# A change to a kernel

A Trainium2 kernel in raw Bass. Each change is traced through the code before it is run; then its result is given, and at the end why.

## The inputs

From the reference program:

~~~python
D_MODEL = 2048
BATCH = 1
SEQ = 256
DEPTH = 1
DEC_BATCH = 8
DEC_SEQ = 4
PAST_LEN = 2048
PAGE_SIZE = 128
MIX_A = D_MODEL // 2
MIX_B = D_MODEL - MIX_A
A_HEAD = 64
A_HEADS = MIX_A // A_HEAD
A_DECAY_RANK = 64
A_ICL_RANK = 64
A_GATE_RANK = 128
A_GN_EPS = A_HEAD * 1e-5
B_HEADS = 4
B_DV = MIX_B // B_HEADS
B_DQK = B_DV // 2
B_CONV = 4
B_CHUNK = 64
PEER_HEADS = 8
PEER_NKEYS = 128
PEER_NEXP = PEER_NKEYS * PEER_NKEYS
PEER_DKEY = 256
PEER_TOPK = 16
PEER_BLOCK = 128
NORM_EPS = 1e-6
A_SHIFT_COLS = 3 * MIX_A + A_DECAY_RANK + A_ICL_RANK + A_GATE_RANK
B_QK_COLS = 2 * B_HEADS * B_DQK
B_REST_COLS = 2 * MIX_B + 2 * B_HEADS
N_IN = A_SHIFT_COLS + B_QK_COLS + B_REST_COLS
A_SPLITS = (MIX_A, 2 * MIX_A, 3 * MIX_A, 3 * MIX_A + A_DECAY_RANK, 3 * MIX_A + A_DECAY_RANK + A_ICL_RANK)
B_SPLITS = (MIX_B, 2 * MIX_B, 2 * MIX_B + B_HEADS)
kernel_name = 'hybrid_rwkv7_mlstm_peer_step'
~~~

The reference program's inputs, by name, type and shape:

~~~text
x_prompt: float32 [1, 256, 2048]
x_sample: float32 [8, 4, 2048]
c_prompt: float32 [1, 2048]
c_sample: float32 [8, 2048]
state_rwkv_shift: float32 [1, 8, 3328]
state_rwkv_wkv: float32 [1, 8, 16, 64, 64]
state_mlstm_conv: float32 [1, 8, 3, 1024]
state_mlstm_C: float32 [1, 8, 4, 128, 256]
state_mlstm_n: float32 [1, 8, 4, 128]
state_mlstm_m: float32 [1, 8, 4]
w_ada: float32 [1, 2048, 12288]
b_ada: float32 [1, 12288]
norm_mix_g: float32 [1, 2048]
w_in: float32 [1, 2048, 6408]
a_mu: float32 [1, 3328]
a_w0: float32 [1, 1024]
a_w2: float32 [1, 64, 1024]
a_a0: float32 [1, 1024]
a_a2: float32 [1, 64, 1024]
a_g2: float32 [1, 128, 1024]
a_kk: float32 [1, 1024]
a_ka: float32 [1, 1024]
a_rk: float32 [1, 16, 64]
a_lnw: float32 [1, 1024]
a_lnb: float32 [1, 1024]
b_conv_w: float32 [1, 4, 1024]
b_conv_b: float32 [1, 1024]
b_ig_bias: float32 [1, 4]
b_fg_bias: float32 [1, 4]
b_norm_g: float32 [1, 1024]
w_out: float32 [1, 2048, 2048]
norm_ffn_g: float32 [1, 2048]
peer_wq: float32 [1, 2048, 2048]
peer_keys: float32 [1, 2, 8, 128, 128]
peer_u: float32 [1, 16384, 2048]
peer_v: float32 [1, 16384, 2048]
w_ada_final: float32 [2048, 4096]
b_ada_final: float32 [4096]
norm_final_g: float32 [2048]
~~~

## The kernel

This version passes the check below. Parts that the changes do not touch are left out, as marked.

~~~python
import math
from contextlib import ExitStack
import numpy as np
import concourse.bass as bass
from concourse import mybir
F32 = mybir.dt.float32
F32R = mybir.dt.float32r
U32 = mybir.dt.uint32
ALU = mybir.AluOpType
ACT = mybir.ActivationFunctionType
AX = mybir.AxisListType
P = 128
D = 2048
KT = D // P
TP, NB, TS = 256, 8, 4
SM = NB * TS
N = TP + SM
NS = NB + 1
MIX = D // 2
MT = MIX // P
AH, AHD = 16, 64
SHIFT = 3 * MIX + 256
AT = SHIFT // P
# ... lines 24 to 32 left out
    at, out = 0, {}
# ... lines 34 to 38 left out
LEVELS = 6
# ... lines 40 to 42 left out
PRM, PRM_N = columns([
# ... lines 44 to 46 left out
ARENA = 53208
RING_SLOTS = 4
M_CST0 = 0
M_MODS = M_CST0 + CST0_N
# ... lines 51 to 54 left out
M_SILC = M_CST1 + (CST1_N + 7) // 8 * 8
AUX, AUX_N = columns([("n0", NB * BH), ("m0", NB), ("conv", MT * NB * 3), ("shift", AT * NB), ("wg", KT * 36),
                      ("w2", MIX), ("a2", MIX), ("g2", MIX)])
M_AUX = M_SILC + KT * 32
# ... lines 59 to 61 left out
M_Q = M_H + KT * N
# ... lines 63 to 80 left out
def constants():
# ... lines 82 to 84 left out
        at, n = cols[name]
# ... lines 86 to 115 left out
    at, n = CST1["sel"]
# ... lines 117 to 122 left out
    fold = np.zeros((P, 4 * NS))
# ... lines 124 to 136 left out
def build(nc, T):
    ctx = ExitStack()
    with ctx:
        kept = ctx.enter_context(nc.sbuf_tensor("kept", [P, M_BASE], F32))
        staged = ctx.enter_context(nc.sbuf_tensor("staged", [P, ARENA - M_BASE], F32))
        ps = [ctx.enter_context(nc.psum_tensor(f"bank{i}", [P, 512], F32)) for i in range(8)]
        sems = {}
        def S(name):
            if name not in sems:
                sems[name] = ctx.enter_context(nc.semaphore(name))
            return sems[name]
        def words(at, *dims, rows=P, first=0):
            mem, at = (kept, at) if at < M_BASE else (staged, at - M_BASE)
            v = mem[first:first + rows, at:at + math.prod(dims)]
            if len(dims) > 1:
                names = "abcd"[:len(dims)]
                v = v.rearrange(f"p ({' '.join(names)}) -> p {' '.join(names)}", **dict(zip(names[1:], dims[1:])))
            return v
        def cst0(name, rows=P):
            return words(M_CST0 + CST0[name][0], CST0[name][1], rows=rows)
        def cst1(name, *dims, rows=P):
            return words(M_CST1 + CST1[name][0], *(dims or (CST1[name][1],)), rows=rows)
        def prm(name, i=None, n=1, rows=P, first=0):
            at, size = PRM[name]
            return words(M_PRM + at + (i or 0), n if i is not None else size, rows=rows, first=first)
        def aux(name, *dims, rows=P):
            return words(M_AUX + AUX[name][0], *(dims or (AUX[name][1],)), rows=rows)
        def over(v, axis, n):
            v = v.unsqueeze(axis)
            return v.broadcast_to([n if i == axis else d for i, d in enumerate(v.shape)])
        ident, ones, iota = cst0("ident"), cst0("ones"), cst0("iota")
        blk = cst1("blk")
        mods = words(M_MODS, 8, KT, NS)
        SH_A, SC_A, G_A, SH_C, SC_C, G_C, SH_F, SC_F = range(8)
# ... lines 171 to 176 stand in the diff
        xsq = words(M_Q + KT * N, KT, N)
        rms = words(M_Q + 2 * KT * N, 2, N)
        gain = words(M_Q + 2 * KT * N + 2 * N, KT, NS)
        craw = words(M_Q + 2 * KT * N + 2 * N + KT * NS, KT, NS)
        csig = words(M_Q + 2 * KT * N + 2 * N + 2 * KT * NS, KT, NS)
        q0 = M_Q
        ZQW = TP + 3 + NB * 7
        ZQS = ZQW + 5
        zq = words(q0, 2, ZQS)
# ... lines 186 to 197 left out
        ZXW = TP + 1 + NB * 5
        zx = words(q4, 2, ZXW + 1)
        zd = words(q4 + 2 * (ZXW + 1), 2, ZXW + 1)
        q5 = M_Q + (q4 + 4 * (ZXW + 1) - M_Q + 7) // 8 * 8
# ... lines 202 to 224 left out
        za = ARENA - (2 * MT + 2) * N
# ... lines 226 to 316 left out
        def parts(name, at, *dims):
            t = nc.alloc_sbuf_tensor_at(name, [P, math.prod(dims)], F32R, offset=base + 4 * at)[:, :]
            if len(dims) > 1:
                names = "abcd"[:len(dims)]
                t = t.rearrange(f"p ({' '.join(names)}) -> p {' '.join(names)}", **dict(zip(names[1:], dims[1:])))
            return t
        ring_lo = parts("ring_lo", M_RING, RING_SLOTS, D)
        hi_front = [parts("hi_front0", q5, D), parts("hi_front1", M_ADAS, D)]
# ... lines 325 to 331 stand in the diff
        def samp(v):
            names = " ".join("xyz"[:len(v.shape) - 2])
            return v[..., TP:N].rearrange(f"p {names} (b t) -> p {names} b t", t=TS)
        ADA_TILES, Z_TILES = KT, 2 * AT - 2
# ... lines 336 to 342 stand in the diff
        segments = [("u", 0), ("u", 1), ("v", 0), ("u", 2), ("v", 1), ("u", 3), ("v", 2), ("v", 3)]
        n_end = n_p + len(segments) * SEG
        landed = [S(f"slot{i}_landed") for i in range(RING_SLOTS)]
# ... lines 346 to 379 left out
        def t_sums(it, level, q, e):
            last = level == LEVELS - 1
            return (4 * (LEVELS - 2) + 2) * it + 4 * (level - 1) + (q if last else 2 * q + e) + 1
# ... lines 383 to 385 left out
        GRAMS, MASKS, X_SUMS = 8 * PAIRS, LEVELS * PAIRS, 2 * LEVELS * PAIRS
# ... lines 387 to 399 stand in the diff
        def _(sp):
            def load(n, src, i=0, wait=True):
                if wait:
                    sp.wait_ge(used, i * RING_SLOTS + (n - RING_SLOTS + 1))
                sp.dma_start(ring[n % RING_SLOTS], src).then_inc(landed[n % RING_SLOTS], 16)
            def ada(j):
                part = ada_order[j]
                w, at = (T["w_ada"], part * D) if part < 6 else (T["w_adaf"], (part - 6) * D)
                for b in range(4):
                    for q in range(4):
                        n = ada_tile(j, b) + q
                        src = w[q * 512:(q + 1) * 512, at + b * 512:at + (b + 1) * 512]
                        if n >= RING_SLOTS:
                            sp.wait_ge(used, n - RING_SLOTS + 1)
                        sp.dma_start(ring[n % RING_SLOTS].rearrange("p (k c) -> p k c", k=4),
                                     src.rearrange("(k p) c -> p k c", p=P)).then_inc(landed[n % RING_SLOTS], 16)
            def tiles(n, src, count, at=0):
                with sp.Fori(0, count // RING_SLOTS) as i:
                    for j in range(RING_SLOTS):
                        load(n + j, src[bass.ds(i * RING_SLOTS + (at + j), 1)].rearrange("o p c -> (o p) c"), i)
            def load_gates(q, i, slot):
# ... lines 421 to 433 stand in the diff
            v_dram = T["peer_v"].rearrange("(a b) d -> b a d", b=NK)
            for s, (what, q) in enumerate(segments):
                n0 = n_p + s * SEG
                if s == 3:
                    for slot in range(2):
                        sp.wait_ge(S(f"gates_stored{slot}"), 16 * (2 * GATE_BODIES + 1))
# ... lines 440 to 448 left out
                else:
                    for half in range(2):
                        with sp.Fori(0, SEG // 16) as i:
                            for j in range(8):
# ... lines 453 to 455 left out
                                sp.wait_ge(used, i * 8 + (n - RING_SLOTS + 1))
# ... lines 457 to 460 left out
            sp.wait_ge(S("y_done"), 1)
            for b in range(4):
                sp.wait_ge(S("y_done_act"), 2 * b + 2)
                sp.wait_ge(S("y_done_pool"), 2 * b + 2)
                sp.dma_start(T["y"][:, 4 * b:4 * b + 4], yn[:, 4 * b:4 * b + 4]).then_inc(S("y_stored"), 16)
            sp.wait_ge(S("y_stored"), 64)
        @block.gpsimd
        def _(pool):
            for name, count in (("z_free", 2), ("zq_free", 2), ("zx_free", 2), ("out_free", 2), ("q_free", 2),
                                ("hot_done", 3), ("gelu_done", 4), ("gates_copied", 3), ("gates_stored0", 16),
                                ("gates_stored1", 16), ("g_mul", 3), ("x1_squared", 1), ("gates_applied", 2)):
                pool.sem_inc(S(name), count)
            def store_c(h):
                pool.wait_ge(S("upd_used"), (h + 1) * NS)
                pool.dma_start(T["c_s"][h], cring[:, h % 2]).then_inc(S(f"c_stored{h % 2}"), 16)
                pool.dma_start(T["c_p"][h], c_out[:, h % 2]).then_inc(S(f"cp_stored{h % 2}"), 16)
            def lo(n, i=0):
                for c in range(2):
                    cols = slice(c * D // 2, (c + 1) * D // 2)
                    pool.wait_ge(S("hi_ready"), i * 8 + (2 * dense_index(n) + c + 1))
                    pool.tensor_tensor(ring_lo[:, n % RING_SLOTS, cols], ring[n % RING_SLOTS][:, cols],
                                       hi_slot(n)[:, cols].bitcast(F32), ALU.subtract).then_inc(S("lo_ready"), 1)
# ... lines 483 to 507 left out
            for p in range(PAIRS):
# ... lines 509 to 524 left out
                if p == 0:
                    pool.wait_ge(S("rk_made"), 2)
                    pool.tensor_tensor(k, k, over(prm("rk"), 2, N), ALU.mult).then_inc(S("rk_ready"), 1)
            pool.wait_ge(S("y_sum"), CH - 2)
            pool.dma_start(wkv_s, T["wkv0"]).then_inc(S("wkv_landed"), 16)
# ... lines 530 to 534 left out
            pool.tensor_tensor(vm, over(vtok_s2, 2, NB), over(over(cst1("seq"), 1, 4), 3, AHD), ALU.mult).then_inc(S("vm_ready"), 1)
            pool.wait_ge(S("state_step"), CH)
            pool.dma_start(T["wkv_p"], state).then_inc(S("wkv_stored"), 16)
            pool.wait_ge(S("wkv_new"), MT)
            pool.dma_start(T["wkv_s"], wkv_s).then_inc(S("wkv_stored"), 16)
            pool.wait_ge(S("wkv_stored"), 32)
            pool.wait_ge(S("gated"), MT)
            pool.dma_start(x1, T["x"]).then_inc(S("reloaded"), 16)
            pool.dma_start(keys, T["keys"]).then_inc(S("reloaded"), 16)
# ... lines 544 to 549 left out
            for kt in H2_POOL:
                h2_kt = h2[:, kt, 0:TP]
                pool.wait_ge(S("xn_ready"), xn_made(kt))
                pool.tensor_scalar(h2_kt, h2_kt, mods[:, SH_C, kt, 0:1], None, ALU.add).then_inc(S("pool_shift"), 1)
# ... lines 554 to 566 left out
        def _(pe):
            def matmul(out, lhsT, rhs, start=True, stop=True):
                return pe.matmul(out, lhsT, rhs, start=start, stop=stop)
            def turn(out, in_):
                return pe.transpose(out, in_, ident[0:in_.shape[0], 0:in_.shape[0]])
            def norm_sum(sq, first, bank, parts, step=0):
                for kt in range(parts):
                    if kt == 0 or step:
                        pe.wait_ge(S("squares"), first + kt * step)
                    mm = matmul(ps[bank][:, 0:N], ones, sq[:, kt, :], kt == 0, kt == parts - 1)
# ... lines 577 to 584 stand in the diff
            def ada_step(j, quarter, q):
# ... lines 586 to 593 stand in the diff
                for i in range(4):
                    for g in range(4):
                        mm = matmul(out[32 * g:32 * g + 32, 0:P], silc[:, 4 * q + i, :],
# ... lines 597 to 615 stand in the diff
                        if kt % 4 == 0:
                            pe.wait_ge(S("act_split"), SPLIT_BASE["h2"] + 1 + sum(t < kt + 4 for t in H2_DVE))
                            pe.wait_ge(S("pool_split"), sum(t < kt + 4 for t in H2_POOL))
                    elif split and kt % SPLITS[split][0] == 0:
                        pe.wait_ge(S("act_split"), SPLIT_BASE[split] + SPLITS[split][1] * (kt // SPLITS[split][0] + 1))
                    cols = slice(kt * P, (kt + 1) * P)
                    for e, (w, a) in enumerate(((w_hi, hi), (w_hi, lo), (w_lo, hi))):
                        mm = matmul(ps[bank][:, 0:N], w[:, cols], a[:, kt, :], kt == 0 and e == 0,
                                    kt == KT - 1 and e == 2)
                mm.then_inc(used, 1)
            def turn_picks(b):
                w = P if b < 2 else SM
# ... lines 628 to 634 stand in the diff
            norm_sum(xsq, 1, 0, KT)
            def shift_turn(b):
                pe.wait_ge(S("ada_copied"), 4 + b + 1)
                if b:
                    pe.wait_ge(S("mods_raw"), 1 + b)
                matmul(ps[3][:, b * 4 * NS:(b + 1) * 4 * NS], adas[:, b * P:(b + 1) * P], cst1("fold")
                       ).then_inc(S("ada_turned"), 1)
# ... lines 642 to 652 left out
                    if b and q == 3:
                        gate_part(b - 1)
# ... lines 655 to 668 stand in the diff
            pe.wait_ge(S("exp_done"), 2)
            for u in range(2 * BH):
# ... lines 671 to 673 left out
                matmul(ps[2 + u % 2][:, 0:N], cst1("sel", BH, P, rows=BH)[:, h, :],
# ... lines 675 to 677 left out
            pe.wait_ge(S("z_free"), 52)
# ... lines 679 to 705 left out
            for h in range(BH):
# ... lines 707 to 732 left out
                for u in range(NS):
# ... lines 734 to 737 left out
                        mm = matmul(out, kwm[:, u, :], vtok_s[:, h, :])
                    else:
# ... lines 740 to 747 stand in the diff
                pe.wait_ge(S("hsq_ready"), h + 1)
                pe.wait_ge(S("upd_used"), h * NS + NS - 1)
# ... lines 750 to 756 stand in the diff
            for f in range(MT):
                for q, w in enumerate((aux("w2"), aux("a2"))):
# ... lines 759 to 769 left out
            for i, f in enumerate(HEAD_ORDER):
                if i >= 4:
                    pe.wait_ge(S("kk_done"), i - 3)
                matmul(ps[head_bank(f)][:, 0:N], cst1("sel")[head_rows(f), (f % 4) * P:(f % 4 + 1) * P],
                       words(M_AUX, N, rows=8, first=head_rows(f).start)).then_inc(S("kk_spread"), 1)
# ... lines 775 to 777 left out
            for p in range(PAIRS):
# ... lines 779 to 824 left out
                for i in range(LEVELS):
# ... lines 826 to 840 left out
                    for q in range(2):
                        if i:
                            pe.wait_ge(S("x_copied"), x_copies(p, i, q))
# ... lines 844 to 850 stand in the diff
                    for h in range(4 * g, 4 * g + 4):
# ... lines 852 to 1084 left out
            def v_tile(n, i, first, last, taken, gelus=None):
# ... lines 1086 to 1092 left out
                for dt, e in turns:
# ... lines 1094 to 1099 left out
                    cols = slice((e * 8 + dt) * P, (e * 8 + dt + 1) * P)
# ... lines 1101 to 1133 left out
        def _(act):
# ... lines 1135 to 1138 left out
            def copy(out, in_):
                return act.activation(out, in_, ACT.Copy)
            def root(out, in_, scale, bias):
                return act.activation(out, in_, ACT.Sqrt, bias=bias, scale=scale)
            def norm_root(roots, c, bank):
                act.wait_ge(S("square_sum"), c)
                root(roots[:, 0, :], ps[bank][:, 0:N], 1.0 / D, eps).then_inc(S("norm_root"), 1)
            def ada_take(j, quarter):
                act.wait_ge(used, ada_tile(j, quarter) + 4)
                copy(adas[:, quarter * P:(quarter + 1) * P], ada_bank(j, quarter)[:, 0:P]).then_inc(S("ada_copied"), 1)
            def ada_store(j):
# ... lines 1150 to 1165 stand in the diff
                    act.wait_ge(used, i * 4 + (n - 1))
                for c in range(2):
                    cols = slice(c * D // 2, (c + 1) * D // 2)
                    copy(hi_slot(n)[:, cols], ring[n % RING_SLOTS][:, cols]).then_inc(S("hi_ready"), 1)
            def split_hi(src, dst, half, name):
                copy(dst[:, half * 8:(half + 1) * 8], src[:, half * 8:(half + 1) * 8]).then_inc(S("act_hi"), 1)
            act.dma_start(craw, T["c"]).then_inc(S("cond_in"), 16)
            act.dma_start(words(M_PRM, PRM_N), T["prm"]).then_inc(S("const_in"), 16)
            act.dma_start(words(M_CST0, CST0_N), T["cst0"]).then_inc(S("const_in"), 16)
            act.dma_start(words(M_CST1, CST1_N), T["cst1"]).then_inc(S("const_in"), 16)
            for half in range(2):
                act.dma_start(xT[:, half * 8:(half + 1) * 8], T["x"][:, half * 8:(half + 1) * 8]).then_inc(S("const_in"), 16)
# ... lines 1178 to 1183 left out
            activate(csig, craw, ACT.Sigmoid).then_inc(S("cond_sig"), 1)
# ... lines 1185 to 1192 left out
            copy(wg_hi, aux("wg", KT, 36)).then_inc(S("act_hi"), 1)
            for b in range(4):
                if b == 3:
                    hi(n_z)
                if b == 0:
                    ada_store(0)
                ada_take(1, b)
                kts = slice(4 * b, 4 * b + 4)
# ... lines 1201 to 1218 stand in the diff
                    copy(zq[:, j % 2, 3:TP + 3], ps[j % 2][:, 0:TP])
                    copy(zqs[:, j % 2, :, 3:7], ps[j % 2][:, TP:N].rearrange("p (b t) -> p b t", t=TS)).then_inc(S("z_free"), 1)
                    copy(zqs[:, j % 2, :, 0:3],
                         conv0[:, bass.ds(i * 4 + j, 1)].rearrange("p o b t -> p (o b) t")).then_inc(S("zq_full"), 1)
                    act.wait_ge(S("conv_ready"), i * 4 + (j + 1))
# ... lines 1224 to 1234 stand in the diff
                             ACT.Sigmoid).then_inc(S("z_free"), 1)
            act.wait_ge(S("exp_arg"), 1)
# ... lines 1237 to 1243 left out
            shift0 = aux("shift", AT, NB)
            def take_z(i, j, n):
                act.wait_ge(used, i * 4 + (n_z + 24 + n + 1))
                if n < 24:
                    hi(n_z + 24 + n + 2, i)
                act.wait_ge(S("zx_free"), i * 4 + (n + 1))
                copy(zx[:, j % 2, 1:TP + 1], ps[j % 2][:, 0:TP])
# ... lines 1251 to 1257 stand in the diff
                take_z(0, j, 24 + j)
            act.wait_ge(S("zx_free"), AT + 2)
            activate(low[0:64, 0, :], low[0:64, 0, :], ACT.Tanh)
            activate(low[:, 1, :], low[:, 1, :], ACT.Sigmoid).then_inc(S("low_ready"), 1)
            for u in range(2 * BH):
                act.wait_ge(S("bc_ready"), u + 1)
                copy(bc[:, u // BH, u % BH, :], ps[2 + u % 2][:, 0:N]).then_inc(S("bc_done"), 1)
# ... lines 1265 to 1273 left out
            for h in range(BH):
                act.wait_ge(S("num_used"), h + 1)
# ... lines 1276 to 1287 stand in the diff
            act.wait_ge(S("c_new"), BH)
            for f in range(MT):
                for q, dst, bias in ((0, sig, "w0"), (1, B, "a0")):
                    act.wait_ge(S("low_sum"), 2 * f + q + 1)
                    activate(dst[:, f, :], ps[2 * q + f % 2][:, 0:N], ACT.Sigmoid, bias=prm(bias, f)).then_inc(S("low_used"), 1)
            act.wait_ge(S("kk_sum"), 1)
            root(headed, ps[4][64:128, 0:N], 1.0, prm("zero", 0, rows=64, first=64)).then_inc(S("kk_root"), 1)
# ... lines 1295 to 1310 left out
            for p in range(PAIRS):
                for u, dst in enumerate((vtok2, ktok2, G, AV)):
                    for half in range(2):
# ... lines 1314 to 1317 left out
                        copy(out, ps[4 + half][:, :].rearrange("p (h x) -> p h x", h=8)).then_inc(S("tok_done"), 1)
# ... lines 1319 to 1322 left out
                for half in range(2):
                    act.wait_ge(S("akv_ready"), 2 * p + half + 1)
# ... lines 1325 to 1331 stand in the diff
                        copy(X[:, 8 * q:8 * q + 8].rearrange("p h t -> p (h t)"), ps[q][:, :]).then_inc(S("x_copied"), 1)
                    if p == 1 and i >= 2:
                        for e in range(2):
# ... lines 1335 to 1341 stand in the diff
                    copy(PU[:, 4 * g:4 * g + 4].rearrange("p h e x -> p (h e x)"), ps[g][:, :]).then_inc(S("pu_act"), 1)
# ... lines 1343 to 1356 left out
            copy(ktok_s2.rearrange("p h x -> p (h x)"), ps[1][:, 0:256]).then_inc(S("tok_done"), 1)
            act.wait_ge(S("x_sum"), X_SUMS + 2)
            copy(X_s.rearrange("p h t -> p (h t)"), ps[0][:, 0:4 * SM]).then_inc(S("x_copied"), 1)
# ... lines 1360 to 1365 left out
            copy(SA_s.rearrange("p h i -> p (h i)"), ps[1][:, 0:256]).then_inc(S("sa_copied"), 1)
# ... lines 1367 to 1376 left out
            for f in range(MT):
# ... lines 1378 to 1382 left out
                root(hrt[:, f % 2, :], ps[f % 2][:, 0:N], 1.0 / AHD, prm("gneps", 0)).then_inc(S("var_root"), 1)
# ... lines 1384 to 1391 left out
            with act.Fori(0, KT // 4) as i:
                for j in range(4):
                    act.wait_ge(used, i * 4 + (n_wo + j + 1))
                    act.wait_ge(S("out_free"), i * 4 + (j + 3))
                    activate(x1sq[:, 1 + j % 2, :], x1[:, bass.ds(i * 4 + j, 1)].rearrange("p o n -> p (o n)"), ACT.Square
                             ).then_inc(S("x1_squared"), 1)
                    hi(n_wo + j + 2, i)
# ... lines 1399 to 1405 stand in the diff
                    copy(h2_hi[:, kt, 0:TP], h2[:, kt, 0:TP]).then_inc(S("act_hi"), 1)
                else:
                    act.wait_ge(S("xn_ready"), xn_made(kt))
                    activate(h2_hi[:, kt, 0:TP], h2[:, kt, 0:TP], ACT.Identity, bias=mods[:, SH_C, kt, 0:1]
                             ).then_inc(S("act_hi"), 1)
            with act.Fori(0, KT // 4) as i:
                for j in range(4):
                    act.wait_ge(used, i * 4 + (n_q + j + 1))
                    hi(n_q + j + 2, i)
                    copy(qT[:, bass.ds(i * 4 + j, 1)].rearrange("p o n -> p (o n)"), ps[j % 2][:, 0:N]).then_inc(S("q_free"), 1)
# ... lines 1416 to 1488 left out
        def _(dve):
# ... lines 1490 to 1497 left out
            def add_bias(first, count):
                m = mods[:, first:first + count].rearrange("p m k s -> p (m k) s")
                link(tt(m, m, over(prm("bada", first * KT, count * KT), 2, NS), ALU.add))
            def split_lo(src, hi, dst, name):
                for half in range(2):
                    kts = slice(half * 8, (half + 1) * 8)
                    dve.wait_ge(S("act_hi"), HI_BASE[name] + half + 1)
                    if name == "h":
                        dve.wait_ge(S("gates_ready"), half + 1)
# ... lines 1507 to 1513 stand in the diff
            tt(wg_lo, aux("wg", KT, 36), wg_hi.bitcast(F32), ALU.subtract).then_inc(S("act_split"), 1)
            dve.wait_ge(S("mods_raw"), 1)
            add_bias(SC_A, 1)
            link(stt(out=gain, in0=mods[:, SC_A], scalar=1.0, in1=over(prm("gmix"), 2, NS), op0=ALU.add, op1=ALU.mult))
# ... lines 1518 to 1520 left out
            hs = samp(hT)
            link(tt(hT[:, :, TP:N], xT[:, :, TP:N], over(rms[:, 1, TP:N], 1, KT), ALU.mult))
            link(tt(hs, hs, over(gain[:, :, 1:], 3, TS), ALU.mult))
            for b in range(4):
# ... lines 1525 to 1533 stand in the diff
                        in1=h_hi[:, kt, 0:TP].bitcast(F32), op0=ALU.add, op1=ALU.subtract).then_inc(S("act_split"), 1)
# ... lines 1535 to 1544 stand in the diff
                    n = 4 * is_k + j
                    dve.wait_ge(S("zq_free"), n + 2)
                    dve.wait_ge(S("zq_full"), n + 1)
                    z = zq[:, j % 2]
                    wcol = [prm("convw", tap * MT + n) for tap in range(CONV)]
                    dve.tensor_copy(cvo[:, n], z[:, TP:TP + 7 * NS].rearrange("p (b t) -> p b t", t=7)[:, :, 0:3])
                    link(ts(conv[:, 0, 0:CW], z[:, 0:CW], wcol[0], prm("convb", n), ALU.mult, ALU.add))
# ... lines 1552 to 1579 left out
            dve.tensor_copy(mo, row["m"][:, TP - 1:N:TS]).then_inc(S("exp_arg"), 1)
# ... lines 1581 to 1778 left out
            for hp in range(2):
                tt(G_s[:, :, :, hp, :], ps[hp][:, 0:256].rearrange("p (q f x) -> p q f x", q=2, f=2),
                   over(over(cst1("sboth"), 1, 2), 1, 2), ALU.mult).then_inc(S("gram_done"), 1)
# ... lines 1782 to 1801 left out
            tt(SAm, over(SA_s, 2, NB), over(over(cst1("seq"), 1, 4), 3, AHD), ALU.mult).then_inc(S("sam_ready"), 1)
# ... lines 1803 to 1814 left out
            for f in range(MT):
# ... lines 1816 to 1819 left out
                link(stt(out=y, in0=y, scalar=prm("lnb", f), in1=k[:, f, :], op0=ALU.add, op1=ALU.add))
                dve.wait_ge(S("gate_sum"), f + 1)
                tt(y, ps[2 + f % 2][:, 0:N], y, ALU.mult).then_inc(S("gated"), 1)
            def gated_add(src, dst, gate, gate_s):
                own = src[:, TP:N].rearrange("p (b t) -> p b t", t=TS)
                link(tt(own, own, over(gate_s, 2, TS), ALU.mult))
                stt(out=dst[:, 0:TP], in0=src[:, 0:TP], scalar=gate, in1=dst[:, 0:TP], op0=ALU.mult, op1=ALU.add)
# ... lines 1827 to 1833 stand in the diff
            dve.memset(x1sq[:, 2], 0.0)
            link(dve.memset(sums, 0.0))
            link(stt(out=gain2, in0=mods[:, SC_C], scalar=1.0, in1=over(prm("gffn"), 2, NS), op0=ALU.add, op1=ALU.mult))
            base = chain.n
            with dve.Fori(0, KT // 4) as i:
                chain.n = i * 4 + base
                for j in range(4):
# ... lines 1841 to 1843 left out
                    dve.wait_ge(used, i * 4 + (n_wo + j + 1))
# ... lines 1845 to 1851 left out
            h2s = samp(h2)
# ... lines 1853 to 1855 left out
            def h2_low(kt):
                dve.wait_ge(S("act_hi"), h2_high(kt))
                stt(out=h2_lo[:, kt, 0:TP], in0=h2[:, kt, 0:TP], scalar=mods[:, SH_C, kt, 0:1],
# ... lines 1859 to 1862 left out
            lows = list(H2_DVE)
            for at, kt in enumerate(XN_ORDER):
# ... lines 1865 to 1871 stand in the diff
                    dve.wait_ge(S("act_hi"), HI_BASE["h2"] + 3)
                    tt(h2_lo[:, :, TP:N], h2[:, :, TP:N], h2_hi[:, :, TP:N].bitcast(F32), ALU.subtract
# ... lines 1874 to 1962 left out
            def v_acts(s, q):
# ... lines 1964 to 1966 left out
                for half in range(2):
# ... lines 1968 to 1996 left out
                    for dt in range(8):
                        k_ = 16 * q + 8 * half + dt
# ... lines 1999 to 2051 left out
def kernel(x_prompt, x_sample, c_prompt, c_sample, state_rwkv_shift, state_rwkv_wkv, state_mlstm_conv,
# ... lines 2053 to 2061 left out
    prm = np.zeros((P, PRM_N), f)
    def vec(name, a):
        at, n = PRM[name]
# ... lines 2065 to 2070 left out
    at = PRM["gatebias"][0]
# ... lines 2072 to 2088 left out
        "w_ada": A(w_ada)[0], "w_adaf": A(w_ada_final), "w_in": tiled(w_in0[:, 0:6400]), "w_g": w_g.reshape(P, -1),
# ... lines 2090 to 2101 left out
    arrays, T = {}, {}
    for name, a in ins.items():
        arrays[f"in_{name}"] = np.ascontiguousarray(a)
        T[name] = nc.dram_tensor(f"in_{name}", a.shape, F32, kind="ExternalInput").ap()
    for name, shape in OUTS.items():
        T[name] = nc.dram_tensor(f"out_{name}", shape, F32, kind="ExternalOutput").ap()
# ... lines 2108 to 2121 left out
~~~

## The check

Each version is built for the chip and then run in the instruction-level simulator with its race detector on. The run must end, and the outputs must be finite and agree with the reference within bounds. A version can fail by a data race, a semaphore race, a deadlock, NaN or inf, wrong values, a read of memory that it has not written, or a refusal by the build. The simulator fills memory that was never written with NaN and refuses most reads of bytes that still belong to an earlier tile. The race detector takes semaphore waits and drains, with what follows from them, as order. Queue order serves between TensorE's matmuls and transposes, except in the row-tile case below; on another engine it does not order a compute instruction's write after an earlier compute instruction's read, whatever the distance. It also counts as data races, when nothing orders them, two engines on one PSUM bank and 32-partition quadrant, reads included; two matmuls from different row tiles of one tiling mode into one bank and quadrant; and two Pool instructions in which different Q7 cores both read or both write the same 16 partitions, the cores being counted from each operand's start partition. A wait on an engine's compute instruction covers its earlier compute instructions. Most reads of SBUF or PSUM bytes last written under another tensor's name are refused, padding included.

## Change 1, to the kernel above

~~~diff
--- before.py
+++ after.py
@@ -171,6 +171,7 @@
         ring = [words(M_RING + i * D, D) for i in range(RING_SLOTS)]
         silc = words(M_SILC, KT, 32)
         adas = words(M_ADAS, D)
+        early_row = words(M_AUX + AUX["wg"][0], P)
         ymix = words(M_YMIX, KT, N)
         hT = words(M_H, KT, N)
         xT = words(M_Q, KT, N)
@@ -325,7 +326,10 @@
         hi_peer = parts("hi_peer", M_HI2, 2, D)
         h_hi, h_lo = parts("h_hi", q5 + D, KT, N), parts("h_lo", M_H, KT, N)
         assert q5 + D + KT * N <= za
-        wg_hi, wg_lo = parts("wg_hi", za, KT, 36), parts("wg_lo", za + KT * 36, KT, 36)
+        early = [words(q5 + D + KT * N + b * D, D) for b in range(2)]
+        assert (q5 + D + KT * N) % 8 == 0 and q5 + D + KT * N + 2 * D <= za + MT * N
+        wg_at = za + MT * N
+        wg_hi, wg_lo = parts("wg_hi", wg_at, KT, 36), parts("wg_lo", wg_at + KT * 36, KT, 36)
         y_hi, y_lo = parts("y_hi", m_yhi, KT, N), parts("y_lo", M_YMIX, KT, N)
         h2_hi, h2_lo = parts("h2_hi", M_H2HI, KT, N), parts("h2_lo", M_H2, KT, N)
         act_hi, act_lo = parts("act_hi", M_VACT, 2, 2, N), parts("act_lo", M_VACT + 4 * N, 2, 2, N)
@@ -336,7 +340,7 @@
         n_ada0 = 0
         n_z = n_ada0 + 2 * ADA_TILES
         n_ada1 = n_z + 50
-        n_wo = n_ada1 + 6 * ADA_TILES
+        n_wo = n_ada1 + 4 * ADA_TILES
         n_q = n_wo + KT
         n_p = n_q + KT
         SEG = QUARTER
@@ -387,13 +391,16 @@
         X_COPIES, T_SUMS = 2 * (LEVELS - 1) * PAIRS, (4 * (LEVELS - 2) + 2) * PAIRS
         ada_order = [SC_A, SH_A, G_A, SH_C, SC_C, G_C, SH_F, SC_F]
         def ada_tile(j, quarter):
-            return (n_ada0 + j * KT if j < 2 else n_ada1 + (j - 2) * KT) + 4 * quarter
+            return (n_ada0 + j * KT if j < 2 else n_ada1 + (j - 4) * KT) + 4 * quarter
         def ada_bank(j, quarter):
             return ps[4 + quarter] if j < 2 else ps[6 + quarter % 2]
         def turn_bank(j):
             return ps[1] if j < 2 else ps[7]
         def parts_turned(j):
-            return j + 4 if j else 1
+            return j + 10 if j else 1
+        def parts_stored(j):
+            return j + 3 if j else 1
+        EARLY_BODIES = 8
         ada_places = []
         block = ctx.enter_context(nc.Block())
         @block.sync
@@ -421,13 +428,42 @@
                 sp.wait_ge(S("gates_applied"), i * 2 + (8 * (q - 1) + slot + 1))
                 at = bass.ds(i * (2 * CHUNK * QUARTER) + slot * CHUNK * QUARTER, CHUNK * QUARTER)
                 sp.dma_start(gates_in[slot], gates_dram[q - 1][:, at]).then_inc(S(f"gates_in{slot}"), 16)
+            def load_z(j, at, i=0):
+                src = T["w_in"][at] if isinstance(i, int) else T["w_in"][bass.ds(i * 4 + at, 1)].rearrange("o p c -> (o p) c")
+                load(n_z + j, src, i)
+            def load_early(q, body, i=0):
+                at = G_A * D + body * 512
+                cols = slice(at, at + 512) if isinstance(i, int) else bass.ds(i * 512 + at, 512)
+                if q >= 2 or body or not isinstance(i, int):
+                    sp.wait_ge(S("early_used"), i * 4 + (4 * body + q - 1))
+                sp.dma_start(early[q % 2].rearrange("p (k c) -> p k c", k=4),
+                             T["w_ada"][q * 512:(q + 1) * 512, cols].rearrange("(k p) c -> p k c", p=P)
+                             ).then_inc(S(f"early{q % 2}_landed"), 16)
+            def load_body(z_j, z_at, body, last=False, i=0):
+                load_early(2, body, i)
+                load_z(z_j, z_at, i)
+                load_early(3, body, i)
+                load_z(z_j + 1, z_at + 1, i)
+                if not last:
+                    load_early(0, body + 1, i)
+                    load_early(1, body + 1, i)
+                load_z(z_j + 2, z_at + 2, i)
+                load_z(z_j + 3, z_at + 3, i)
             for j in range(2):
                 ada(j)
-            tiles(n_z, T["w_in"], 24, AT)
-            tiles(n_z + 24, T["w_in"], 24)
+            for j in range(4):
+                load_z(j, AT + j)
+            for q in range(2):
+                load_early(q, 0)
+            with sp.Fori(0, 5) as i:
+                load_body(4, AT + 4, 0, i=i)
+            with sp.Fori(0, 2) as i:
+                load_body(24, 0, 5, i=i)
+            load_body(32, 8, 7, last=True)
+            tiles(n_z + 36, T["w_in"], 12, 12)
             for j in range(2):
-                load(n_z + 48 + j, T["w_in"][24 + j])
-            for j in range(2, 8):
+                load_z(48 + j, 24 + j)
+            for j in range(4, 8):
                 ada(j)
             tiles(n_wo, T["w_out"], KT)
             tiles(n_q, T["w_q"], KT)
@@ -577,8 +613,8 @@
                 mm.then_inc(S("square_sum"), 1)
             def ada_turn(j):
                 pe.wait_ge(S("ada_copied"), 4 * (j + 1))
-                if j > 2:
-                    pe.wait_ge(S("mods_raw"), parts_turned(j - 1))
+                if j >= 4:
+                    pe.wait_ge(S("mods_raw"), parts_stored(j - 1))
                 for b in range(4):
                     mm = matmul(turn_bank(j)[:, b * 4 * NS:(b + 1) * 4 * NS], adas[:, b * P:(b + 1) * P], cst1("fold"))
                 mm.then_inc(S("ada_turned"), 1)
@@ -586,8 +622,8 @@
                 nth = 4 * j + quarter
                 if q == 0 and j:
                     pe.wait_ge(S("ada_copied"), nth - 3 if j == 1 else nth - 1)
-                if q == 0 and j > 2 and quarter == 1:
-                    pe.wait_ge(S("mods_raw"), parts_turned(j - 1))
+                if q == 0 and j >= 4 and quarter == 1:
+                    pe.wait_ge(S("mods_raw"), parts_stored(j - 1))
                 out = ada_bank(j, quarter)
                 n = ada_tile(j, quarter) + q
                 arrived(pe, n)
@@ -597,19 +633,34 @@
                                     ring[n % RING_SLOTS][:, i * 512 + g * P:i * 512 + (g + 1) * P],
                                     q == i == 0, q == i == 3)
                 mm.then_inc(used, 1)
-                if quarter == 0 and j > 0 and j != 2 and q == 3:
+                if quarter == 0 and (j == 1 or j > 4) and q == 3:
                     ada_turn(j - 1)
             def ada_quarter(j, quarter):
                 for q in range(4):
                     ada_step(j, quarter, q)
-            pending = [(j, quarter, q) for j in range(2, 8) for quarter in range(4) for q in range(4)]
+            pending = [(j, quarter, q) for j in range(4, 8) for quarter in range(4) for q in range(4)]
+            def early_step(i, q):
+                pe.wait_ge(S(f"early{q % 2}_landed"), i * 32 + 16 * (q // 2 + 1))
+                if q == 0:
+                    pe.wait_ge(S("ada_copied"), i + 8)
+                for k_ in range(4):
+                    for g in range(4):
+                        mm = matmul(ps[6][32 * g:32 * g + 32, 0:P], silc[:, 4 * q + k_, :],
+                                    early[q % 2][:, k_ * 512 + g * P:k_ * 512 + (g + 1) * P],
+                                    q == k_ == 0, q == k_ == 3)
+                mm.then_inc(S("early_used"), 1)
+            def early_turn(i):
+                pe.wait_ge(S("ada_copied"), i + 9)
+                matmul(ps[7][:, bass.ds(i * (4 * NS), 4 * NS)], early_row, cst1("fold")).then_inc(S("ada_turned"), 1)
             def ada_more(count):
                 ada_places.append(count)
                 for _ in range(min(count, len(pending))):
                     ada_step(*pending.pop(0))
-            def dense(n, hi, lo, i, bank, split=None):
+            def dense(n, hi, lo, i, bank, split=None, middle=None):
                 w_hi, w_lo = hi_slot(n), ring_lo[:, n % RING_SLOTS]
                 for kt in range(KT):
+                    if kt == 8 and middle is not None:
+                        early_step(i, middle)
                     if kt % 8 == 0:
                         pe.wait_ge(S("lo_ready"), i * 8 + (2 * dense_index(n) + kt // 8 + 1))
                     if split == "h2":
@@ -628,7 +679,7 @@
                 for q in range(3):
                     mm = turn(ps[4 + b][:, q * P:q * P + w], pick[0:w, b, q, :])
                 mm.then_inc(S("picks_turned"), 1)
-            pe.wait_ge(S("cond_ready"), 1)
+            pe.wait_ge(S("inputs_ready"), 1)
             for q in range(4):
                 ada_quarter(0, q)
             pe.wait_ge(S("const_in"), 80)
@@ -655,14 +706,17 @@
             shift_turn(3)
             gate_part(3).then_inc(S("gates_ready"), 1)
             pe.wait_ge(S("mods_raw"), 1)
-            with pe.Fori(0, 6) as i:
+            with pe.Fori(0, EARLY_BODIES) as i:
                 for j in range(4):
                     pe.wait_ge(S("z_free"), i * 4 + (j + 1))
-                    dense(n_z + j, h_hi, h_lo, i, j % 2, "h")
-            with pe.Fori(0, 6) as i:
+                    dense(n_z + j, h_hi, h_lo, i, j % 2, "h", {0: 0, 2: 3}.get(j))
+                    if j < 2:
+                        early_step(i, j + 1)
+                early_turn(i)
+            with pe.Fori(0, 4) as i:
                 for j in range(4):
-                    pe.wait_ge(S("z_free"), i * 4 + (24 + j + 1))
-                    dense(n_z + 24 + j, h_hi, h_lo, i, j % 2, "h")
+                    pe.wait_ge(S("z_free"), i * 4 + (32 + j + 1))
+                    dense(n_z + 32 + j, h_hi, h_lo, i, j % 2, "h")
             for j in range(2):
                 pe.wait_ge(S("z_free"), 48 + j + 1)
                 dense(n_z + 48 + j, h_hi, h_lo, 0, j % 2, "h")
@@ -740,8 +794,6 @@
                         matmul(out, ktok[:, 0, h, :], vtok[:, 0, h, :], True, False)
                         mm = matmul(out, ktok[:, 1, h, :], vtok[:, 1, h, :], False, True)
                     mm.then_inc(S("upd_ready"), 1)
-                    if u in (1, 4):
-                        ada_more(2 if u == 1 else 1)
                 if h + 1 < BH:
                     scores(h + 1)
                 ada_more(1)
@@ -750,7 +802,7 @@
                 for i in range(2):
                     mm = matmul(ps[5][:, 0:N], ones, hsq[:, i, :], i == 0, i == 1)
                 mm.then_inc(S("ms_ready"), 1)
-                ada_more(3)
+                ada_more(1)
             ada_more(3)
             pe.wait_ge(S("low_ready"), 1)
             pe.wait_ge(S("ms_root"), BH)
@@ -844,7 +896,6 @@
                             if i < LEVELS - 1:
                                 times(2 + q, q, Tt, X).then_inc(S("t_sum"), 1)
                             times(q, q, X, Tt).then_inc(S("t_sum"), 1)
-                    ada_more(1)
                 pe.wait_ge(S("t_added"), T_ADDS * (p + 1))
                 pe.wait_ge(S("akv_done"), 2 * (p + 1))
                 for g in range(4):
@@ -1150,16 +1201,20 @@
                 act.wait_ge(S("ada_turned"), parts_turned(j))
                 copy(mods[:, ada_order[j]].rearrange("p k s -> p (k s)"),
                      turn_bank(j)[:, 0:KT * NS]).then_inc(S("mods_raw"), 1)
-            pending = [(j, q) for j in range(2, 8) for q in range(4)]
+            pending = [(j, q) for j in range(4, 8) for q in range(4)]
             ada_steps = [0]
             def ada_more(count):
                 assert ada_places[len(ada_steps) - 1] == count
-                ada_steps.append(min(ada_steps[-1] + count, 96))
-                while 24 - len(pending) < ada_steps[-1] // 4:
+                ada_steps.append(min(ada_steps[-1] + count, 64))
+                while 16 - len(pending) < ada_steps[-1] // 4:
                     j, q = pending.pop(0)
-                    if q == 0 and j > 2:
+                    if q == 0 and j > 4:
                         ada_store(j - 1)
                     ada_take(j, q)
+            def early_take(i, first):
+                act.wait_ge(S("early_used"), i * 4 + 4 * (first + 1))
+                act.wait_ge(S("ada_turned"), i + (first + 5))
+                copy(early_row, ps[6][:, 0:P]).then_inc(S("ada_copied"), 1)
             def hi(n, i=0):
                 act.wait_ge(landed[n % RING_SLOTS], (i + (n // RING_SLOTS + 1)) * 16)
                 if n >= n_z + 2:
@@ -1201,18 +1256,20 @@
                 act.wait_ge(S("ada_turned"), 2 + b)
                 copy(mods[:, SH_A, kts].rearrange("p k s -> p (k s)"),
                      ps[3][:, b * 4 * NS:(b + 1) * 4 * NS]).then_inc(S("mods_raw"), 1)
-                act.wait_ge(S("h_ready"), 2 * b + 1)
+                act.wait_ge(S("inputs_ready"), 1 + 2 * b + 1)
                 for kt in range(4 * b, 4 * b + 4):
                     activate(h_hi[:, kt, 0:TP], hT[:, kt, 0:TP], ACT.Identity, bias=mods[:, SH_A, kt, 0:1]
                              ).then_inc(S("act_hi"), 1)
-                act.wait_ge(S("h_ready"), 2 * b + 2)
+                act.wait_ge(S("inputs_ready"), 1 + 2 * b + 2)
                 copy(h_hi[:, kts, TP:N], hT[:, kts, TP:N]).then_inc(S("act_hi"), 1)
             hi(n_z + 1)
             zqs = zq[:, :, TP + 3:ZQW].rearrange("p s (b t) -> p s b t", t=7)
             conv0 = aux("conv", MT, NB, 3)
-            act.wait_ge(S("pads_ready"), 2)
+            act.wait_ge(S("inputs_ready"), 11)
             with act.Fori(0, 2) as i:
                 for j in range(4):
+                    if j == 3:
+                        early_take(i, 0)
                     act.wait_ge(used, i * 4 + (n_z + j + 1))
                     hi(n_z + j + 2, i)
                     act.wait_ge(S("zq_free"), i * 4 + (j + 1))
@@ -1224,11 +1281,15 @@
                     activate(conv[:, 1, 0:TP + 56], conv[:, 0, 0:TP + 56], ACT.Sigmoid).then_inc(S("sig_ready"), 1)
             with act.Fori(0, 2) as i:
                 for j in range(4):
+                    if j == 3:
+                        early_take(i, 2)
                     act.wait_ge(used, i * 4 + (n_z + 8 + j + 1))
                     hi(n_z + 8 + j + 2, i)
                     copy(bv[:, bass.ds(i * 4 + j, 1)].rearrange("p o n -> p (o n)"), ps[j % 2][:, 0:N]).then_inc(S("z_free"), 1)
             with act.Fori(0, 2) as i:
                 for j in range(4):
+                    if j == 3:
+                        early_take(i, 4)
                     act.wait_ge(used, i * 4 + (n_z + 16 + j + 1))
                     hi(n_z + 16 + j + 2, i)
                     activate(ymix[:, bass.ds(i * 4 + (MT + j), 1)].rearrange("p o n -> p (o n)"), ps[j % 2][:, 0:N],
@@ -1251,7 +1312,14 @@
                 copy(zxs[:, j % 2, :, 1:5], ps[j % 2][:, TP:N].rearrange("p (b t) -> p b t", t=TS)).then_inc(S("z_free"), 1)
                 src = shift0[:, n] if isinstance(i, int) else shift0[:, bass.ds(i * 4 + n, 1)].rearrange("p o b -> p (o b)")
                 copy(zxs[:, j % 2, :, 0], src).then_inc(S("zx_full"), 1)
-            with act.Fori(0, 6) as i:
+            with act.Fori(0, 2) as i:
+                for j in range(4):
+                    if j == 3:
+                        early_take(i, 6)
+                    take_z(i, j, j)
+            act.wait_ge(S("ada_turned"), 13)
+            copy(mods[:, G_A:G_A + 2].rearrange("p m k s -> p (m k s)"), ps[7][:, 0:2 * KT * NS]).then_inc(S("mods_raw"), 1)
+            with act.Fori(2, 6) as i:
                 for j in range(4):
                     take_z(i, j, j)
             for j in range(2):
@@ -1276,12 +1344,10 @@
                 activate(hsq, hh, ACT.Square).then_inc(S("hsq_ready"), 1)
                 if h + 1 < BH:
                     decays(h + 1)
-                ada_more(2)
-                ada_more(1)
                 ada_more(1)
                 act.wait_ge(S("ms_ready"), h + 1)
                 root(rec[:, 1, :], ps[5][:, 0:N], 1.0 / DV, eps).then_inc(S("ms_root"), 1)
-                ada_more(3)
+                ada_more(1)
             ada_more(3)
             act.wait_ge(S("c_stored0"), 32)
             act.wait_ge(S("small_stored"), 48)
@@ -1325,7 +1391,6 @@
                     copy(AV[:, 8 * half:8 * half + 8, 1], ps[4 + half][:, :].rearrange("p (h x) -> p h x", h=8)
                          ).then_inc(S("akv_done"), 1)
                 ada_more(1)
-                ada_more(1)
                 for i in range(1, LEVELS):
                     for q in range(2):
                         act.wait_ge(S("x_sum"), x_sums(p, i, q))
@@ -1335,7 +1400,6 @@
                             f = 2 * (i - 2) + e
                             act.wait_ge(S("rk_sum"), f + 1)
                             copy(k[:, f, :], ps[4 + e][:, 0:N]).then_inc(S("rk_taken"), 1)
-                    ada_more(1)
                     ada_more(1)
                 for g in range(2):
                     act.wait_ge(S("pu_ready"), 4 * p + g + 1)
@@ -1399,7 +1463,7 @@
             norm_root(rms2, 2, 2)
             for at, kt in enumerate(HI_ORDER):
                 if at == 2:
-                    act.wait_ge(S("h_ready"), 9)
+                    act.wait_ge(S("inputs_ready"), 12)
                     copy(h2_hi[:, :, TP:N], h2[:, :, TP:N]).then_inc(S("act_hi"), 1)
                 if kt in H2_POOL:
                     act.wait_ge(S("pool_shift"), H2_POOL.index(kt) + 1)
@@ -1507,7 +1571,7 @@
                     tt(dst[:, kts], src[:, kts], hi[:, kts].bitcast(F32), ALU.subtract).then_inc(S("act_split"), 1)
             dve.wait_ge(S("cond_sig"), 1)
             link(dve.memset(silc, 0.0))
-            tt(silc[:, :, 0:NS], craw, csig, ALU.mult).then_inc(S("cond_ready"), 1)
+            tt(silc[:, :, 0:NS], craw, csig, ALU.mult).then_inc(S("inputs_ready"), 1)
             dve.wait_ge(S("norm_root"), 1)
             link(dve.reciprocal(rms[:, 1, :], rms[:, 0, :]))
             dve.wait_ge(S("act_hi"), 1)
@@ -1525,9 +1589,9 @@
                 kts = slice(4 * b, 4 * b + 4)
                 m = mods[:, SH_A, kts]
                 dve.wait_ge(S("mods_raw"), 2 + b)
-                tt(m, m, over(prm("bada", SH_A * KT + 4 * b, 4), 2, NS), ALU.add).then_inc(S("h_ready"), 1)
-                dve.wait_ge(S("h_ready"), 2 * b + 1)
-                tt(hs[:, kts], hs[:, kts], over(mods[:, SH_A, kts, 1:], 3, TS), ALU.add).then_inc(S("h_ready"), 1)
+                tt(m, m, over(prm("bada", SH_A * KT + 4 * b, 4), 2, NS), ALU.add).then_inc(S("inputs_ready"), 1)
+                dve.wait_ge(S("inputs_ready"), 1 + 2 * b + 1)
+                tt(hs[:, kts], hs[:, kts], over(mods[:, SH_A, kts, 1:], 3, TS), ALU.add).then_inc(S("inputs_ready"), 1)
                 for kt in range(4 * b, 4 * b + 4):
                     dve.wait_ge(S("act_hi"), HI_BASE["h"] + 5 * b + kt % 4 + 1)
                     stt(out=h_lo[:, kt, 0:TP], in0=hT[:, kt, 0:TP], scalar=mods[:, SH_A, kt, 0:1],
@@ -1535,10 +1599,10 @@
                 dve.wait_ge(S("act_hi"), HI_BASE["h"] + 5 * b + 5)
                 tt(h_lo[:, kts, TP:N], hT[:, kts, TP:N], h_hi[:, kts, TP:N].bitcast(F32), ALU.subtract
                    ).then_inc(S("act_split"), 1)
-            dve.memset(zq, 0.0).then_inc(S("pads_ready"), 1)
-            dve.memset(zx, 0.0).then_inc(S("pads_ready"), 1)
+            dve.memset(zq, 0.0).then_inc(S("inputs_ready"), 1)
+            dve.memset(zx, 0.0).then_inc(S("inputs_ready"), 1)
             CW = TP + 56
-            dve.wait_ge(S("pads_ready"), 2)
+            dve.wait_ge(S("inputs_ready"), 11)
             for is_k in range(2):
                 scale = 1.0 if is_k == 0 else DQK ** -0.5
                 for j in range(4):
@@ -1827,7 +1891,7 @@
                 return tt(dst[:, TP:N], src[:, TP:N], dst[:, TP:N], ALU.add)
             dve.wait_ge(S("gated"), MT)
             split_lo(ymix, y_hi, y_lo, "y")
-            dve.wait_ge(S("mods_raw"), parts_turned(7))
+            dve.wait_ge(S("mods_raw"), parts_stored(7))
             add_bias(2, 6)
             dve.wait_ge(S("reloaded"), 32)
             sums = x1sq[:, 0]
@@ -1865,7 +1929,7 @@
                 h2_row(kt)
                 if at == 1:
                     link(tt(h2[:, :, TP:N], h2[:, :, TP:N], over(ps[3][:, TP:N], 1, KT), ALU.mult))
-                    tt(h2s, h2s, over(mods[:, SH_C, :, 1:], 3, TS), ALU.add).then_inc(S("h_ready"), 1)
+                    tt(h2s, h2s, over(mods[:, SH_C, :, 1:], 3, TS), ALU.add).then_inc(S("inputs_ready"), 1)
                 if at % 2 and at > 1:
                     h2_low(lows.pop(0))
                 if at == 5:
~~~

### Trace

1. Hunks in order.
- New `early_row` lies over aux `wg` (128 words).
- Two `early` buffers of D words start at q5 + D + KT*N, and `wg_hi`/`wg_lo` move from `za` to `za + MT*N`.
- `n_wo` drops by 32 tiles. `ada_tile`, `parts_turned` and the new `parts_stored` are renumbered.
- SP gains `load_early`/`load_body`, with semaphores `early0_landed`, `early1_landed` and `early_used`.
- PE gains `early_step` (ps[6]) and `early_turn` (ps[7]) inside eight z bodies. Some `ada_more` places go.
- ACT gains `early_take` and one store of G_A and SH_C. Matching `ada_more` places go.
- `cond_ready`, `h_ready` and `pads_ready` merge into `inputs_ready`.

2. Do the z tiles still arrive in order? AT = 3328/128 = 26. Tiles 0..3 come from AT..AT+3. Five bodies give tiles 4..23 from AT+4..AT+23, two bodies give 24..31 from 0..7, and the last body gives 32..35 from 8..11. `tiles(n_z + 36, ..., 12, 12)` gives 36..47 from 12..23, then 48 and 49 come from 24 and 25. All 50 are present. Each waits for `used >= n - 3`; tile 0 has n = 32 and waits for 29. `n_wo` moves from 82+96 = 178 to 82+64 = 146, both 2 mod 4, so the slot phase holds.

3. Early reuse: tile t = 4*body+q goes to buffer q%2, so tile t-2 must be used. The wait is `i * 4 + (4 * body + q - 1)` = t-1 uses, which includes tile t-2. Only tiles 0 and 1 skip it. In the loops at i=0, body+1=1, q=0 waits for 3; at the last, body 7, q=3 waits for 30. PE waits for `i * 32 + 16 * (q // 2 + 1)`: body 0 q=2 gives 32 on early0, body 7 q=3 gives 256 on early1. Two DMAs never share a semaphore in flight, since the second is issued after PE used the first. That answers the DMA page's warning about partial counts of 16.

4. Columns: `G_A * D + body * 512` runs over parts 2 and 3, bodies 0..3 for G_A and 4..7 for SH_C. The steps run q = 0 (middle of dense 0), 1, 2 (after dense 0 and dense 1), 3 (middle of dense 2). The `silc` index 4q+k_ matches the (k p) row grouping.

5. Can SP, PE and ACT lock? For body b, SP waits for early use 4b+1, which PE makes inside dense 4b, whose z tile is already loaded. Use 4b+2 follows dense 4b. Use 4b+3 needs early tile 2, sent first. Use 4b+4 needs early tile 3 and z tile 4b+2, both sent earlier. ACT at j==3 has already waited for dense 2, hence for four uses. `early_turn` waits for the copy, which needs nothing later from PE. `load_early(0, body+1)` stands before z 4b+6, and PE reaches step 2 without that tile. No cycle appears.

6. Bank 6: ada parts 0 and 1 give `ada_copied` 8. Body i starts after `i + 8`, so after the take of body i-1. ACT reads after `early_used` 4(i+first+1): 4 for body 0, 16 for body 3, 32 for body 7. PE and ACT therefore alternate on the bank. The dense group open in ps[0] or ps[1] is another bank, so its written-bits survive a first matmul in ps[6], as the Trainium skill's PSUM page says of zero regions. The four outputs are column tiles with one full-height row tile.

7. `early_row`: ACT waits for `ada_turned` 5 for body 0 (1 + 4 shift turns) and 12 for body 7, then overwrites. The old readers of those bytes are ACT's `wg_hi` copy and DVE's `wg_lo` subtraction. Both precede `act_split` counts that PE waits for before the z tiles, and `early_used` carries this back to ACT. PE reads after `i + 9`.

8. Bank 7: ada quarter (1,3) was copied within the 8. Turns write 36 columns each, 8*36 = 288 = 2*KT*NS, matching the store of two parts. ACT waits for 13 = 5+8. That store makes `mods_raw` 6 = `parts_stored(3)`.

9. Is ps[6] safe at part 4? Quarter (4,0) waits only for nth-1 = 15, while the last early take is count 16. The preceding `early_turn(7)` on PE waited for 16, which closes it. (4,1) writes ps[7] after `mods_raw` 6. `ada_turn(4)` needs 20 copies = 16+4, and makes turn 14 = `parts_turned(4)`. Its store is 7 = `parts_stored(4)`, which (5,1) awaits. DVE's last wait is 10 = 1+4+1+4. Under that name `adas` was last read by shift turn 3, which ACT awaited as count 5; the z tiles read its bytes as `hi_front1`, and ACT's wait for `used` in `ada_take` follows them.

10. `ada_more`: per head PE keeps 1 and 1, and so does ACT, then 3 each. Per pair ACT drops one before the levels and one in each of five levels, 6 in all, while PE drops one in each of six. Removed steps: 4*5 + 2*6 = 32 (two pairs of 64-token chunks assumed from 256 tokens), exactly the 96-64 cut. Coverage is thus no worse than before.

11. `inputs_ready`: cond is 1, h gives 2..9, pads 10 and 11, h2 12. All increments are DVE's. ACT waits for 2+2b, 3+2b, 11 and 12; DVE waits for 2+2b and 11; PE for 1. The values agree. Leftover uses of the old names would be in unseen lines.

12. `Fori(2, 6)` keeps i*4 absolute, so `take_z` counts 9..24 are right. The new matmul output `ps[7][:, bass.ds(...)]` is fp32 in PSUM, at most column 288 of 512.

13. Space: za = 53208 - 18*288 = 48024, and `wg_at` = 50328. wg needs 1152 words, ending at 51480, inside the arena. `early` may reach into the first MT*N words of `za`. Who writes those words during z tiles 0..31 is in left-out lines. A writer from tile 32 on is ordered by PE's used count, since early step 31 precedes dense 32. At its start, `early` could meet `rms` or `gain` only if q5 is small; csig ends at M_Q + 10224 and `early` starts at q5 + 6656. The printed lines show no overlap, and the assertions bound the top.

14. The forecast is a clean run. The riskiest access is the pair of `early` buffers reaching toward `za`, bounded by the new assertion and ordered by `early_used`. In banks 6 and 7 the waits `i + 8`, `i + 9` and 13, with those on `early_used` and for `mods_raw` 6, close the new handovers. The remaining doubt is the unseen placement.

Verdict before the run: it passes the check (chance of passing: 77 in 100).

### Result

The version passed the check. It also gave the right result on a Trainium2 chip.

## Why change 1 passed

A near version deadlocked:

~~~text
DeadlockException: Deadlock detected!
simulate(): machine quiescent with 65 timeline(s) still parked — deadlock:
  core 0 I-113: parked on SemWait { wait: SyncWait { sync_type: semaphore, id: 104, ant_name: Some("weights_used"), wait_mode: sem_ge_imm, wait_value: Some(22), wait_reg: None }, receive_overhead_ns: 0 }
  core 0 I-14531: parked on SemWait { wait: SyncWait { sync_type: semaphore, id: 168, ant_name: Some("ada_turned"), wait_mode: sem_ge_imm, wait_value: Some(1), wait_reg: None }, receive_overhead_ns: 8 }
[cut]
~~~

From that version to this one:

~~~diff
--- before.py
+++ after.py
@@ -614,5 +614,6 @@
             def ada_turn(j):
                 pe.wait_ge(S("ada_copied"), 4 * (j + 1))
-                pe.wait_ge(S("mods_raw"), parts_stored(j - 1))
+                if j >= 4:
+                    pe.wait_ge(S("mods_raw"), parts_stored(j - 1))
                 for b in range(4):
                     mm = matmul(turn_bank(j)[:, b * 4 * NS:(b + 1) * 4 * NS], adas[:, b * P:(b + 1) * P], cst1("fold"))
@@ -633,5 +634,5 @@
                                     q == i == 0, q == i == 3)
                 mm.then_inc(used, 1)
-                if quarter == 0 and j > 4 and q == 3:
+                if quarter == 0 and (j == 1 or j > 4) and q == 3:
                     ada_turn(j - 1)
             def ada_quarter(j, quarter):
~~~

The easiest place to break was the renumbered turn schedule. `ada_turn` now serves part 0 and parts 4 to 7. Part 1 goes through `shift_turn` and parts 2 and 3 through `early_turn`. The call condition therefore has to keep part 0, and `(j == 1 or j > 4)` does: `ada_turn(0)` is issued after step (1, 0, 3).

In the near version the condition was `j > 4`, so part 0 was never turned. ACT's `ada_store(0)` waits for `parts_turned(0)` = 1, which is the message's `ada_turned` >= 1. ACT never reaches `ada_take(1, 0)`, so `ada_copied` stays at 4 while `shift_turn(0)` needs 5. PE likely stops there; the interleaving lines are left out. SP's `weights_used` >= 22 fits ada tile 25, since 25 - 3 = 22.

The second line is needed too. Without `if j >= 4`, `ada_turn(0)` would wait for `parts_stored(-1)` = 2, while the store that raises `mods_raw` to 1 waits for that very turn. That case alone is not run. The rule is in the code: every wait needs an increment that does not itself depend on the wait.

The trace in hindsight. The forecast was right. Steps 3, 5, 6, 8, 9 and 11 carry it: early reuse, the order of loads and uses, banks 6 and 7, and the renumbered counts recount correctly. The trace did not test the turn of part 0: step 1 calls the hunks "renumbered", step 7 takes the first of its 5 turns as given, and step 9 starts at part 4, so the calling condition and the `if j >= 4` guard went unexamined. Step 10 assumed two pairs, and step 13 rested on left-out lines for the words below `wg_at` and for q5. The pass settles both placement doubts in the simulator, and the separate chip run gave the right result.

To carry over. When a change renumbers parts and sends some through new code, list each part's turn, store and waiter, part 0 included, and evaluate every call condition and guard at the first index as well as at the new ones.
